# A change to a kernel

A Trainium2 kernel in raw Bass. Each change is traced through the code before it is run; then its result is given, and at the end why.

## The inputs

From the reference program:

~~~python
D_MODEL = 1024
BATCH = 1
SEQ = 512
DEPTH = 2
GRID_W = 64
CTX_LEN = 256
HEAD_DIM = 64
ATT_HEADS = (D_MODEL // 2) // HEAD_DIM
ATT_KV_HEADS = ATT_HEADS // 4
ATT_GROUP = ATT_HEADS // ATT_KV_HEADS
ATT_WIDTH = ATT_HEADS * HEAD_DIM
KV_WIDTH = ATT_KV_HEADS * HEAD_DIM
WINDOW = 128
BLOCK = 128
ROPE_BASE = 10000.0
RWKV_HEADS = (D_MODEL // 2) // HEAD_DIM
RWKV_WIDTH = RWKV_HEADS * HEAD_DIM
DECAY_LORA = 64
ICLR_LORA = 64
GATE_LORA = 128
MLP_HIDDEN = 4 * D_MODEL
N_EVEN = (DEPTH + 1) // 2
N_ODD = DEPTH // 2
NORM_EPS = 1e-6
GN_EPS = 64e-5
ATT_SPLITS = (ATT_WIDTH, KV_WIDTH, KV_WIDTH)
RWKV_SPLITS = (RWKV_WIDTH, RWKV_WIDTH, RWKV_WIDTH, DECAY_LORA, DECAY_LORA, ICLR_LORA, ICLR_LORA, GATE_LORA)
ATT_IN_WIDTH = ATT_WIDTH + 2 * KV_WIDTH
RWKV_IN_WIDTH = 3 * RWKV_WIDTH + 2 * DECAY_LORA + 2 * ICLR_LORA + GATE_LORA
AB_IN_WIDTH = ATT_IN_WIDTH + RWKV_IN_WIDTH
MIX_WIDTH = ATT_WIDTH + RWKV_WIDTH
F32 = jnp.float32
_drawn_inputs = setup_inputs
def setup_inputs(seed: int = 0) -> dict:
    key = jax.random.key(seed)
    ks = jax.random.split(key, 26)
    D = D_MODEL
    def nrm(k, shape, s):
        return jax.random.normal(k, shape, F32) * s
    return {
        'x': nrm(ks[0], (BATCH, SEQ, D), 1.0),
        'c': nrm(ks[1], (BATCH, D), 1.0),
        'ctx': nrm(ks[2], (BATCH, CTX_LEN, D), 1.0),
        'c_ctx': nrm(ks[3], (D,), 1.0),
        'mod_w': nrm(ks[4], (DEPTH, D, 6 * D), 0.5 * D ** -0.5),
        'mod_b': nrm(ks[5], (DEPTH, 6 * D), 0.02),
        'norm_g': 1.0 + nrm(ks[6], (DEPTH, 4, D), 0.02),
        'mlp_w1': nrm(ks[7], (DEPTH, D, MLP_HIDDEN), D ** -0.5),
        'mlp_w2': nrm(ks[8], (DEPTH, MLP_HIDDEN, D), MLP_HIDDEN ** -0.5),
        'ab_w_in': nrm(ks[9], (N_EVEN, D, AB_IN_WIDTH), D ** -0.5),
        'ab_w_out': nrm(ks[10], (N_EVEN, MIX_WIDTH, D), MIX_WIDTH ** -0.5),
        'att_sink': nrm(ks[11], (N_EVEN, ATT_HEADS), 0.5),
        'rwkv_mu': jax.random.uniform(ks[12], (N_EVEN, RWKV_IN_WIDTH), F32, 0.0, 1.0),
        'rwkv_w0': nrm(ks[13], (N_EVEN, 2, RWKV_WIDTH), 0.5),
        'rwkv_w2': nrm(ks[14], (N_EVEN, 2, DECAY_LORA, RWKV_WIDTH), 0.5 * DECAY_LORA ** -0.5),
        'rwkv_a0': nrm(ks[15], (N_EVEN, 2, RWKV_WIDTH), 0.5),
        'rwkv_a2': nrm(ks[16], (N_EVEN, 2, ICLR_LORA, RWKV_WIDTH), 0.5 * ICLR_LORA ** -0.5),
        'rwkv_g2': nrm(ks[17], (N_EVEN, GATE_LORA, RWKV_WIDTH), GATE_LORA ** -0.5),
        'rwkv_kk': 0.85 + nrm(ks[18], (N_EVEN, RWKV_WIDTH), 0.05),
        'rwkv_ka': 1.0 + nrm(ks[19], (N_EVEN, RWKV_WIDTH), 0.05),
        'rwkv_rk': nrm(ks[20], (N_EVEN, RWKV_HEADS, HEAD_DIM), 0.1),
        'rwkv_ln_w': 1.0 + nrm(ks[21], (N_EVEN, RWKV_WIDTH), 0.02),
        'rwkv_ln_b': nrm(ks[22], (N_EVEN, RWKV_WIDTH), 0.02),
        'conv_w_in': nrm(ks[23], (N_ODD, D, 3 * D), D ** -0.5),
        'conv_w': nrm(ks[24], (N_ODD, 3, D), 3.0 ** -0.5),
        'conv_w_out': nrm(ks[25], (N_ODD, D, D), D ** -0.5),
    }
def setup_inputs(seed=0):
    import zlib
    import numpy as np
    out = dict(_drawn_inputs(seed))
    spreads = {}
    factors = {'norm_g': 2.715,
     'att_sink': 64.0,
     'rwkv_w2': 2.894,
     'rwkv_kk': 61.21,
     'rwkv_ka': 2.758,
     'rwkv_ln_w': 38.814,
     'rwkv_ln_b': 34.924}
    for name, (base, spread) in spreads.items():
        noise = np.random.default_rng([zlib.crc32(name.encode()), seed]).standard_normal(out[name].shape)
        drawn = base * np.exp(spread * noise) if base else spread * noise
        out[name] = __import__('jax').numpy.asarray(drawn.astype(out[name].dtype))
    for name, factor in factors.items():
        out[name] = (out[name] * factor).astype(out[name].dtype)
    return out
~~~

## The kernel

This version passes the check below. Parts that the changes do not touch are left out, as marked.

~~~python
_PRM = [("modb0", 48), ("modb1", 48), ("g00", 8), ("g01", 8), ("g02", 8), ("g03", 8), ("g10", 8), ("g11", 8),
        ("g12", 8), ("g13", 8), ("mu", 15), ("w0", 8), ("a0", 8), ("kk", 4), ("ka", 4), ("rk", 4), ("lnw", 4),
        ("lnb", 4), ("cw", 24), ("sink", 8), ("c", 16)]
_CST = [("ident", 128), ("ones", 128), ("onesh", 128), ("scan", 768), ("upper", 64), ("upper_eq", 64), ("lower", 64),
        ("lvl1", 64), ("lvl1t", 64), ("eye64", 64), ("lvl", 5 * 64)]
_CSA = [("rot", 128), ("sel", 512), ("cos", 512), ("sin", 512), ("band_lo", 128), ("band_hi", 128)]
def _columns(table):
    at, out = 0, {}
    for name, n in table:
        out[name] = (at, n)
        at += n
    return out, at
# ... lines 13 to 39 left out
def build(nc, A):
# ... lines 41 to 45 left out
    MUL, ADD, SUB, MAX, MIN = ALU.mult, ALU.add, ALU.subtract, ALU.max, ALU.min
    P = 128
    T = A["x"].shape[2]
    C = A["ctx"].shape[2]
    KT = A["x"].shape[1]
    N = C + T
# ... lines 52 to 56 left out
    Q = 64
    G = 2 * N // P
    GD = N // P
    GC = C // P
# ... lines 61 to 71 left out
    def sb(stack, name, shape, dt=F32):
        return stack.enter_context(nc.sbuf_tensor(own(name), shape, dt))
    def sems(stack, *names):
        return [stack.enter_context(nc.semaphore(own(n))) for n in names]
# ... lines 76 to 92 left out
    psum = [top.enter_context(nc.psum_tensor(f"bank{i}", [P, 1024], F32)) for i in range(4)]
    def bank(i, lo=0, hi=512):
        return psum[i // 2][:, (i % 2) * 512 + lo:(i % 2) * 512 + hi]
    def K(name, lo=0, hi=None):
        a, n = cst_at[name]
        return cst[:, a + lo:a + (n if hi is None else hi)]
# ... lines 99 to 104 left out
    raw_loaded = sems(top, "raw_loaded0", "raw_loaded1")
    hi_ready = sems(top, "hi_ready0", "hi_ready1")
    split_ready = sems(top, "split_ready0", "split_ready1")
    mod_used = sems(top, "mod_used0", "mod_used1")
    tile_done = [sems(top, f"tile_done{s}0", f"tile_done{s}1") for s in range(2)]
    tile_free = [sems(top, f"tile_free{s}0", f"tile_free{s}1") for s in range(2)]
# ... lines 111 to 120 left out
    def keep_warm(n, out, width=512):
        for _ in range(n):
            nc.tensor.matmul(out[:, 0:width], K("ones"), cst[:, 0:width], start=True, stop=True)
# ... lines 124 to 131 left out
    def act_hi(act, n, W, up=0):
# ... lines 133 to 135 left out
        nc.scalar.activation(W[0][n % 2][:], raw[n % 2][:], ACT.Copy).then_inc(hi_ready[n % 2], 1)
# ... lines 137 to 172 left out
    with ExitStack() as st:
# ... lines 174 to 176 left out
        S = sems(st, "const_in", "x_in", "csig", "cs_ready", "mod_done", "mod_ready", "sq_ready", "sq_used",
# ... lines 178 to 181 left out
        with nc.Block() as block:
# ... lines 183 to 193 left out
            def _(act):
# ... lines 195 to 212 left out
                for k in range(KT):
# ... lines 214 to 220 left out
                    nc.scalar.activation(hT[0][:, k], f, ACT.Copy).then_inc(hhi_ready, 1)
# ... lines 222 to 267 left out
    with ExitStack() as st:
# ... lines 269 to 271 left out
        S = sems(st, "mus_ready", "pad_ready", "pad_used", "base_ready", "mixed", "dve_chain")
# ... lines 273 to 368 left out
    with ExitStack() as st:
        sq = [sb(st, f"ksq{i}", [P, N]) for i in range(2)]
        nrm = sb(st, "knorm", [P, PAIRS, N])
        S = sems(st, "ksq_ready", "knorm_sum", "knorm_used", "knorm_ready", "vt_done", "dve_chain")
        ksq_ready, knorm_sum, knorm_used, knorm_ready, vt_done, dve_chain = S
        with clear_then_block(S) as block:
# ... lines 375 to 377 left out
                    last = nc.tensor.transpose(psum[3][:, g * P:(g + 1) * P], kvT[:, 1, g * P:(g + 1) * P], K("ident"))
# ... lines 379 to 388 left out
            def _(act):
                for p in range(PAIRS):
                    act.wait_ge(knorm_sum, p + 1)
                    nc.scalar.activation(nrm[:, p, :], psum[1 + p % 2][:, 0:N], ACT.Sqrt).then_inc(knorm_used, 1)
# ... lines 393 to 408 left out
    NQ = T // P
    with ExitStack() as st:
# ... lines 411 to 420 left out
        S = sems(st, "sel_ready", "kd_done", "q_done", "kd_ready", "q_ready", "vs_ready", "s_done", "banded",
# ... lines 422 to 424 left out
        units = [(i, b, h) for i in range(2) for b in range(NQ) for h in range(2)]
# ... lines 426 to 434 left out
        with nc.Fori(0, 2) as kv:
            with clear_then_block(S) as block:
                @block.scalar
                def _(act):
# ... lines 439 to 441 left out
                    nc.scalar.activation(vS[:], vtok[:, :, bass.ds(kv * HD, HD)], ACT.Copy).then_inc(vs_ready, 1)
                    act.wait_ge(kd_done, 1)
                    nc.scalar.activation(kd[:, 0:C], psum[0][:, 0:C], ACT.Copy).then_inc(sel_ready, 1)
# ... lines 445 to 473 left out
                def _(pe):
                    pe.wait_ge(sel_ready, 1)
                    for lo, hi in ((0, C), (C, 512), (512, N)):
                        nc.tensor.matmul(psum[0][:, lo:hi], selS[:, 0, :], kvT[:, 0, lo:hi], start=True, stop=True)
                    for a, lo, hi in ((0, C, 512), (256, 512, N)):
                        last = nc.tensor.matmul(psum[1][:, a:a + hi - lo], selS[:, 1, :], kvT[:, 0, lo:hi],
# ... lines 480 to 485 left out
                    keep_warm(6, bank(6))
                    def scores(u):
                        i, b, h = units[u]
                        r = slice(h * HD, (h + 1) * HD)
                        lhs = qs[i][r, b * P:(b + 1) * P]
# ... lines 491 to 493 left out
                        t = psum[u % 2]
                        nc.tensor.matmul(t[:, 0:C], lhs, kd[r, 0:C], start=True, stop=True)
                        at = C + js[0] * P
                        n0 = min(len(js) * P, 512 - C)
                        last = nc.tensor.matmul(t[:, C:C + n0], lhs, kd[r, at:at + n0], start=True, stop=True)
                        if len(js) == 3:
                            last = nc.tensor.matmul(t[:, 512:512 + P], lhs, kd[r, at + n0:at + n0 + P], start=True,
                                                    stop=True)
                        last.then_inc(s_done, 1)
                    def products(u):
                        i, b, h = units[u]
# ... lines 505 to 516 left out
                    keep_warm(4, bank(6))
                    for u in range(NU):
                        if u in (1, 2):
                            keep_warm(2, bank(7))
# ... lines 521 to 524 left out
                        for c in range(4):
                            last = nc.tensor.transpose(transposed_at(u, c), pr[u % 2][:, c * P:(c + 1) * P],
                                                       K("ident"))
# ... lines 528 to 533 left out
                        if n == 5:
                            nc.tensor.transpose(transposed_at(u, 4), pr[u % 2][:, 4 * P:5 * P], K("ident"))\
# ... lines 536 to 539 left out
                    for i in range(2):
                        pe.wait_ge(o_ready, NU)
                        for b in range(NQ):
                            last = nc.tensor.transpose(bank(i, b * P, (b + 1) * P), oS[:, i, b, :], K("ident"))
                        last.then_inc(ot_done, 1)
                @block.vector
                def _(dve):
# ... lines 547 to 553 left out
                    nc.vector.tensor_tensor(tmp[0][:], psum[0][:, C:N], KA("cos"), MUL)
                    link(nc.vector.tensor_tensor(tmp[1][:], psum[1][:, 0:T], KA("sin"), MUL))
                    link(nc.vector.tensor_tensor(kd[:, C:N], tmp[0][:], tmp[1][:], ADD))
                    dve.sem_inc(kd_ready, 1)
                    for i in range(2):
# ... lines 559 to 561 left out
                        link(nc.vector.tensor_tensor(qs[i][:], tmp[0][:], tmp[1][:], ADD))
                        dve.sem_inc(q_ready, 1)
                    bands = [1]
                    def maximum(u):
                        i, b, h = units[u]
                        e, t = u % 4, psum[u % 2]
                        dve.wait_ge(s_done, u + 1)
                        for c, j in enumerate(keys(b)):
                            if j != b:
                                a = C + c * P
                                nc.vector.tensor_tensor(t[:, a:a + P], t[:, a:a + P],
                                                        KA("band_lo" if j < b else "band_hi"), ADD)\
# ... lines 574 to 576 left out
                        link(nc.vector.reduce_max(mx[:, e:e + 1], t[:, 0:width(u)], AX.X))
# ... lines 578 to 580 left out
                    def denominator(u):
                        e = u % 4
                        dve.wait_ge(exp_ready, 2 * u + 2)
                        link(nc.vector.tensor_tensor(den[:, e:e + 1], rs[:, e:e + 1], es[:, e:e + 1], ADD))
                        link(nc.vector.reciprocal(den[:, e:e + 1], den[:, e:e + 1]))
                    def output(u):
                        i, b, h = units[u]
# ... lines 588 to 595 left out
                        if u + 2 < NU:
                            maximum(u + 2)
                        if u >= 1:
                            output(u - 1)
                    output(NU - 1)
                    for i in range(2):
                        dve.wait_ge(ot_done, i + 1)
                        nc.vector.tensor_copy(attT[:, 2 * kv + i, :], bank(i))
    att_in.close()
# ... lines 605 to 611 stand in the diff
    vs = sb(drw, "vs", [P, 2, N])
    AR = sb(drw, "AR", [P, G, 2, P])
    bt = sb(drw, "bt", [P, 2, N])
    kt = sb(drw, "kt", [P, 2, N])
    PC = sb(drw, "PC", [P, NCH])
    def chunked(ap):
        return ap.rearrange("p (n t) -> p n t", t=Q)
    def tiled(ap):
        return ap.rearrange("p (g t) -> p g t", t=P)
    with nc.Fori(0, PAIRS) as p:
        with ExitStack() as st:
# ... lines 623 to 626 left out
            S = sems(st, "lw_in", "lora_done", "sig_ready", "cum_ready", "exc_ready", "exp_ready", "kp_ready",
                     "bb_ready", "vs_ready", "bsum_in", "bsum_done", "dve_chain")
            (lw_in, lora_done, sig_ready, cum_ready, exc_ready, exp_ready, kp_ready, bb_ready, vs_ready, bsum_in,
             bsum_done, dve_chain) = S
            with clear_then_block(S) as block:
# ... lines 632 to 635 left out
                def _(pe):
                    pe.wait_ge(lw_in, 16)
                    for kind in range(2):
                        for d in range(2):
                            r = slice(d * HD, (d + 1) * HD)
                            for lo, hi in ((0, 512), (512, N)):
                                last = nc.tensor.matmul(psum[2 * kind + d][:, lo:hi], lws[r, kind, :],
# ... lines 643 to 646 left out
                    keep_warm(4, bank(7))
                    pe.wait_ge(bsum_in, 1)
                    nc.tensor.matmul(bank(0), K("onesh"), bb[:, 0, 0:T], start=True, stop=True).then_inc(bsum_done, 1)
                    keep_warm(1, bank(7))
                @block.scalar
                def _(act):
                    for kind, (dst, bias) in enumerate(((sg, "w0"), (al, "a0"))):
                        for d in range(2):
                            act.wait_ge(lora_done, 2 * kind + d + 1)
                            nc.scalar.activation(dst[:, d, :], psum[2 * kind + d][:, 0:N], ACT.Sigmoid,
                                                 bias=prm[:, bass.ds(prm_at[bias][0] + 4 * d + p, 1)])\
                                .then_inc(sig_ready, 1)
                    nc.scalar.activation(vs[:, 0, :], vT[:, p, :], ACT.Copy)
                    nc.scalar.activation(kkS[:], kkT[:, p, :], ACT.Copy)
                    nc.scalar.activation(rS[:], rT[:, p, :], ACT.Copy).then_inc(vs_ready, 1)
                    act.wait_ge(vs_ready, 1)
                    nc.scalar.activation(vs[:, 1, 0:C], vs[:, 0, 0:C][:, ::-1], ACT.Copy)
                    nc.scalar.activation(vs[:, 1, C:N], vs[:, 0, C:N][:, ::-1], ACT.Copy).then_inc(vs_ready, 1)
# ... lines 665 to 678 left out
                def _(dve):
                    link = Chain(dve, dve_chain)
                    dve.wait_ge(sig_ready, 2)
                    nc.vector.tensor_tensor_scan(cum[:, 0, :], K("scan"), sg[:, 0, :], 0.0, MUL, ADD)
                    nc.vector.tensor_tensor_scan(cum[:, 1, :][:, ::-1], K("scan"), sg[:, 1, :][:, ::-1], 0.0, MUL,
                                                 ADD).then_inc(cum_ready, 1)
                    ka = prm[:, bass.ds(prm_at["ka"][0] + p, 1)]
                    link(nc.vector.tensor_scalar(oka[:], ka, -1.0, 1.0, MUL, ADD))
                    dve.wait_ge(sig_ready, 4)
                    link(nc.vector.tensor_scalar(kp[:], al[:], ka, oka[:], MUL, ADD))
# ... lines 689 to 696 left out
                    ordered(kt, lambda o, rd, d: nc.vector.tensor_tensor(o, rd(kp[:, d, :]), rd(Pn[:, d, :]), MUL))
                    dve.wait_ge(bb_ready, 1)
                    link(ordered(bt, lambda o, rd, d: nc.vector.tensor_tensor(o, rd(bb[:, d, :]), rd(Pn[:, d, :]), MUL)))
                    dve.wait_ge(exp_ready, 2)
                    dve.wait_ge(vs_ready, 2)
                    nc.vector.tensor_tensor(AR[:, GC:GD, 1, :], tiled(rS[:]), tiled(Pp[:, 0, C:N]), MUL)
                    nc.vector.tensor_tensor(AR[:, GD + GC:G, 1, :], tiled(rS[:][:, ::-1]),
# ... lines 704 to 707 left out
                    link(nc.vector.tensor_tensor(bb[:, 1, 0:T], kp[:, 0, C:N], kp[:, 1, C:N], ADD))
# ... lines 709 to 712 left out
                    for d, n0, n1, rd in ((0, 0, GD, lambda ap: ap[:, 0:N]),
                                          (1, GD, GD + GC, lambda ap: ap[:, 0:C][:, ::-1]),
                                          (1, GD + GC, G, lambda ap: ap[:, C:N][:, ::-1])):
                        nc.vector.scalar_tensor_tensor(AR[:, n0:n1, 0, :], tiled(rd(kkS[:])), -1.0,
                                                       tiled(rd(Pv[:, d, :])), MUL, MUL)
                    dve.wait_ge(bsum_done, 1)
                    nc.vector.tensor_tensor(vT[:, p, C:N], bank(0), vT[:, p, C:N], MUL)
        with ExitStack() as st:
            att_, btt, ktt, vtt = (sb(st, n, [P, G, P]) for n in ("at_tok", "b_tok", "k_tok", "v_tok"))
            LT, X, XT, W1, MT = (sb(st, n, [P, 2 * G, Q]) for n in ("LT", "X", "XT", "W1", "MT"))
            RBT, RKT = (sb(st, n, [P, 4 * (GD - GC), Q]) for n in ("RBT", "RKT"))
# ... lines 724 to 734 stand in the diff
            NBT = 3
            def half(i):
                return slice(i * Q, (i + 1) * Q)
            def is_lat(g):
                return g % GD >= GC
            def lat(k):
                return k - 2 * GC * (1 + k // (2 * GD))
            def lat_blocks(b):
                ks = [2 * g + h for g in range(4 * b, 4 * b + 4) for h in range(2) if is_lat(g)]
# ... lines 744 to 749 stand in the diff
                return bank((2 * b + 1, 6 + b % 2)[c], 0, 4 * Q)
            def of_chunks(t, b):
                return t[:, 8 * b:8 * b + 8, :].rearrange("p (g c) j -> p g c j", c=2)
            def by_head(t, k0, k1):
                return t[:, k0:k1, :].rearrange("p (g h) j -> p h g j", h=2)
            with clear_then_block(S) as block:
                @block.sync
                def _(sp):
                    with sp.Fori(0, TURNS) as t:
                        for s in range(2):
                            n = S_MOD + s
                            sp.wait_ge(mod_used[n % 2], TURNS * p + t + nth(n))
# ... lines 762 to 770 stand in the diff
                                       kt[:, g // GD, (g % GD) * P:(g % GD + 1) * P],
                                       vs[:, g // GD, (g % GD) * P:(g % GD + 1) * P])[i]
# ... lines 773 to 826 stand in the diff
                            k = 2 * g + h
                            nc.tensor.matmul(bank(2 * b, (k - 8 * b) * Q, (k - 8 * b + 1) * Q)[half(c)],
                                             MT[half(c), k, :], vtt[half(c), g, h * Q:(h + 1) * Q], start=True,
                                             stop=True)
                        for g, h, c in units(b):
                            k, n = 2 * g + h, 2 * g + c
                            last = nc.tensor.matmul(by_chunk(n, b)[half(h)],
# ... lines 834 to 853 stand in the diff
                            n, at = ND * d + s, (s - C // Q) * Q
                            for h in range(2):
                                nc.tensor.matmul(bank(2 + d, at, at + Q)[half(h)], Z[half(h), d, s, :],
                                                 AR[half(h), n // 2, 1, half(n % 2)], start=True, stop=True)
                    def own_out(s):
                        for d in range(2):
                            n = ND * d + s
                            g, c = n // 2, n % 2
                            at = (4 * d + (s - C // Q) // 2) * Q
                            for h in range(2):
                                o = bank(4 + c, at, at + Q)[half(h)]
                                nc.tensor.matmul(o, U[half(c), 2 * g + h, :], RBT[half(c), lat(2 * g + h), :],
                                                 start=True, stop=False)
                                last = nc.tensor.matmul(o, vtt[half(c), g, h * Q:(h + 1) * Q],
                                                        RKT[half(c), lat(2 * g + h), :], start=False, stop=True)
                        return last
                    for s in range(ND):
                        pe.wait_ge(z_ready, s + 1)
                        for d in range(2):
                            n = ND * d + s
                            for h in range(2):
                                at = (2 * (s % 2) + d) * Q
                                last = nc.tensor.matmul(bank(6 + h, at, at + Q)[half(n % 2)], E[half(h), n, :],
                                                        Z[half(h), d, s, :], start=True, stop=True)
# ... lines 878 to 881 left out
                        for d in range(2):
                            n = ND * d + s
                            g, c = n // 2, n % 2
                            for h in range(2):
                                last = nc.tensor.matmul(bank(s % 2, d * Q, (d + 1) * Q)[half(h)],
                                                        btt[half(c), g, h * Q:(h + 1) * Q], U[half(c), 2 * g + h, :],
# ... lines 888 to 893 left out
                        pe.wait_ge(mod_used[s], TURNS * p + (S_IN // 2 + TURNS))
                    pe.wait_ge(z_ready, ND + 1)
                    for t in range(TURNS):
                        for s in range(2):
                            for m in range(2):
                                at = 4 * t + 2 * s + m
                                last = nc.tensor.matmul(bank(0, at, at + 1),
                                                        msum[s][:, 256 * t + m * P:256 * t + (m + 1) * P],
                                                        K("ones", 0, 1), start=True, stop=True)
# ... lines 903 to 914 stand in the diff
                        for c in range(2):
                            i = nc.scalar.activation(of_chunks(E, b)[:, :, c, :],
                                                     chunk_bank(b, c).rearrange("p (g j) -> p g j", j=Q), ACT.Copy)
# ... lines 918 to 933 stand in the diff
                            n = S_MOD + s
                            r = raw[n % 2]
                            pool.wait_ge(raw_loaded[n % 2], 16 * TURNS * p + 16 * t + 16 * (n // 2 + 1))
                            nc.gpsimd.tensor_tensor(r[:], r[:], cs[:, :, 0].unsqueeze(2).to_broadcast([P, KT, 256]),
                                                    MUL).then_inc(mprod_ready, 1)
                            for i, w in enumerate((4, 2)):
                                pool.wait_ge(mprod_ready, 6 * t + (3 * s + i + 1))
                                nc.gpsimd.tensor_tensor(r[:, 0:w, :], r[:, 0:w, :], r[:, w:2 * w, :], ADD)\
                                    .then_inc(mprod_ready, 1)
                            pool.wait_ge(mprod_ready, 6 * t + (3 * s + 3))
                            nc.gpsimd.tensor_tensor(msum[s][:, bass.ds(256 * t, 256)], r[:, 0, :], r[:, 1, :], ADD)\
                                .then_inc(mod_used[n % 2], 1)
                @block.vector
                def _(dve):
                    link = Chain(dve, dve_chain)
                    def wide(name, n, lo=0, hi=None):
                        return K(name, lo, hi).unsqueeze(1).to_broadcast([P, n, Q])
                    def wide2(name, n):
                        return K(name).unsqueeze(1).unsqueeze(1).to_broadcast([P, 2, n, Q])
# ... lines 953 to 986 stand in the diff
                        nc.vector.tensor_copy(F[:, k, :], cols(2 * b, b))
                        for c in range(2):
                            i = nc.vector.tensor_tensor(of_chunks(GP, b)[:, :, c, :],
                                                        chunk_bank(b, c).rearrange("p (g j) -> p g j", j=Q),
                                                        PC[:, k].rearrange("p (g c) -> p g c", c=2)[:, :, c]
                                                        .unsqueeze(2).to_broadcast([P, 4, Q]), MUL)
                        i.then_inc(fg_ready, 1)
                    dve.wait_ge(fg_ready, NBT)
                    dve.sem_inc(z_ready, 1)
                    for s in range(ND):
                        for d in range(2):
                            n = ND * d + s
                            i = nc.vector.scalar_tensor_tensor(Z[:, d, s + 1, :], Z[:, d, s, :], PC[:, n:n + 1],
                                                               GP[:, n, :], MUL, ADD)
# ... lines 1001 to 1003 left out
                        uf = [t[half(c), :, :].rearrange("p (d g h) v -> p d g h v", d=2, h=2)[:, :, s // 2, :, :]
                              for t in (U, F)]
                        up_ = psum[3][half(c), :].rearrange("p (h w) -> p h w", h=2)[:, :, 2 * Q * c:2 * Q * c + 2 * Q]
                        nc.vector.tensor_tensor(uf[0], up_.rearrange("p h (d v) -> p d h v", d=2), uf[1], ADD)\
                            .then_inc(u_ready, 1)
                        dve.wait_ge(zp_done, s + 1)
                        for d in range(2):
                            n = ND * d + s
                            i = nc.vector.scalar_tensor_tensor(Z[:, d, s + 1, :], bank(c, d * Q, (d + 1) * Q),
                                                               PC[:, n:n + 1], Z[:, d, s + 1, :], MUL, ADD)
# ... lines 1014 to 1016 left out
                    own_ = psum[2][:, :].rearrange("p (c d s j) -> p d s c j", c=2, d=2, j=Q)
                    for d in range(2):
# ... lines 1019 to 1021 left out
                        else:
                            link(nc.vector.tensor_tensor(y, bank(3), y, ADD))
                        y4 = y.rearrange("p (s c j) -> p s c j", c=2, j=Q)
                        link(nc.vector.tensor_tensor(y4, own_[:, d], y4, ADD))
                    nc.vector.tensor_copy(rT[:, p, :], yS[:])
                    dve.wait_ge(mod_done, 1)
                    nc.vector.tensor_tensor(mod[:, bass.ds(4 * TURNS * p + 16, 4 * TURNS)], bank(0, 0, 4 * TURNS),
                                            prm[:, bass.ds(4 * TURNS * p + 16, 4 * TURNS)], ADD)
# ... lines 1030 to 1033 left out
    with ExitStack() as st:
# ... lines 1035 to 1037 left out
        S = sems(st, "g2_in", "mean_done", "yc_ready", "gsq_ready", "var_done", "root_ready", "yn_ready", "ys_ready",
                 "gate_done", "o_ready", "hi_made", "dve_chain", "lo_made")
        (g2_in, mean_done, yc_ready, gsq_ready, var_done, root_ready, yn_ready, ys_ready, gate_done, o_ready, hi_made,
         dve_chain, lo_made) = S
        with clear_then_block(S) as block:
# ... lines 1043 to 1046 left out
            def _(pe):
                for i in range(PAIRS):
                    nc.tensor.matmul(bank(i), K("onesh"), rT[:, i, :], start=True, stop=True).then_inc(mean_done, 1)
# ... lines 1050 to 1053 left out
                for i in range(PAIRS):
                    pe.wait_ge(gsq_ready, i + 1)
                    nc.tensor.matmul(bank(i), K("onesh"), sq[i % 2][:], start=True, stop=True).then_inc(var_done, 1)
            @block.scalar
            def _(act):
# ... lines 1059 to 1063 left out
                nc.scalar.activation(h[0][:, 0:PAIRS, :], attT, ACT.Copy).then_inc(hi_made, 1)
# ... lines 1065 to 1074 left out
                for i in range(PAIRS):
                    act.wait_ge(o_ready, i + 1)
                    nc.scalar.activation(h[0][:, PAIRS + i, :], rT[:, i, :], ACT.Copy).then_inc(hi_made, 1)
            @block.vector
            def _(dve):
                link = Chain(dve, dve_chain)
                for i in range(PAIRS):
                    dve.wait_ge(mean_done, i + 1)
                    nc.vector.scalar_tensor_tensor(rT[:, i, :], bank(i), -1.0 / HD, rT[:, i, :], MUL, ADD)\
# ... lines 1084 to 1088 left out
                for i in range(PAIRS):
                    dve.wait_ge(ys_ready, i + 1)
                    link(nc.vector.tensor_tensor(rT[:, i, :], rT[:, i, :], vT[:, i, C:N], ADD))
# ... lines 1092 to 1134 left out
    def norms(layer, g_post, gate_tile, g_pre=None, pre_layer=None, pre_tile=None):
        with ExitStack() as st:
# ... lines 1137 to 1139 left out
            S = sems(st, "sq_ready", "sq_used", "root_ready", "x_ready", "hf_ready", "hs_ready", "hhi_ready", "hf_used",
                     "dve_chain", "out_done")
            sq_ready, sq_used, root_ready, x_ready, hf_ready, hs_ready, hhi_ready, hf_used, dve_chain, out_done = S
            rounds = 2 if g_pre else 1
            pre_at = 48 * pre_layer + pre_tile if g_pre else None
            with clear_then_block(S) as block:
                @block.scalar
                def _(act):
                    for r in range(rounds):
                        for k in range(KT):
                            i = r * KT + k
                            if r:
                                act.wait_ge(x_ready, k + 1)
# ... lines 1153 to 1158 left out
                    if rounds == 1:
                        for k in range(KT):
                            act.wait_ge(x_ready, k + 1)
# ... lines 1162 to 1164 left out
                    for k in range(KT):
# ... lines 1166 to 1170 left out
                        nc.scalar.activation(h[0][:, k], f[:], ACT.Copy).then_inc(hhi_ready, 1)
# ... lines 1172 to 1178 left out
                def _(dve):
# ... lines 1180 to 1186 left out
                    for k in range(KT):
                        link(nc.vector.tensor_tensor(yb[:, k, :], yb[:, k, :], rst[0][:], MUL))
                        nc.vector.scalar_tensor_tensor(x[:, k, :], yb[:, k, :], nsc[:, 2, k:k + 1], x[:, k, :], MUL, ADD)\
                            .then_inc(x_ready, 1)
# ... lines 1191 to 1205 left out
    def mlp(n0, last_phase):
        with ExitStack() as st:
# ... lines 1208 to 1210 left out
            S = sems(st, "sq_ready", "hid_hi", "hid_ready", "dve_chain")
            sq_ready, hid_hi, hid_ready, dve_chain = S
            NB = 32
            with clear_then_block(S) as block:
# ... lines 1215 to 1234 left out
                def _(act):
                    act_hi(act, n0, W)
                    act_hi(act, n0 + 1, W)
                    def quarter(up, ahead):
                        for j in range(8):
                            n = n0 + j
                            if j < 4:
                                for m in range(2):
# ... lines 1243 to 1247 left out
                                    nc.scalar.activation(hid[0][:, t], sq[t % 2][:], ACT.Copy).then_inc(hid_hi, 1)
# ... lines 1249 to 1285 left out
    with ExitStack() as st:
# ... lines 1287 to 1289 left out
        S = sems(st, "u_ready", "c1_ready", "cv_ready", "chi_ready", "cv_used", "dve_chain")
        u_ready, c1_ready, cv_ready, chi_ready, cv_used, dve_chain = S
        dense(S_CIN, 12, lambda t: gates[:, t, :] if t < 2 * KT else u[:, t - 2 * KT, 1:T + 1], W, h)
        with clear_then_block(S) as block:
# ... lines 1294 to 1308 left out
            def _(act):
                for k in range(KT):
# ... lines 1311 to 1316 left out
                    nc.scalar.activation(h[0][:, k], cv[k % 2][:], ACT.Copy).then_inc(chi_ready, 1)
# ... lines 1318 to 1329 left out
def kernel(**inputs):
# ... lines 1331 to 1335 left out
    T, C, D = v["x"].shape[1], v["ctx"].shape[1], v["x"].shape[2]
# ... lines 1337 to 1365 left out
    at, n = _columns(_PRM)
# ... lines 1367 to 1383 left out
~~~

## The check

Each version is built for the chip and then run in the instruction-level simulator with its race detector on. The run must end, and the outputs must be finite and agree with the reference within bounds. A version can fail by a data race, a semaphore race, a deadlock, NaN or inf, wrong values, a read of memory that it has not written, or a refusal by the build. The simulator fills memory that was never written with NaN and refuses most reads of bytes that still belong to an earlier tile.

## Change 1, to the kernel above

~~~diff
--- before.py
+++ after.py
@@ -605,7 +605,7 @@
     NCH = 2 * N // Q
     ND = N // Q
     TURNS = (S_OUT - S_MOD) // PAIRS // 2
-    WARM = 256
+    WARM = 0
     LVL = 5
     drw = ExitStack()
     lws = sb(drw, "lws", [P, 2, P])
@@ -724,11 +724,12 @@
             yS = sb(st, "yS", [P, T])
             Z = sb(st, "Z", [P, 2, ND + 1, Q])
             F, E, GP, U = LT, X, MT, W1
-            S = sems(st, "t_done", "t_ready", "pb_done", "pk_done", "l_done", "pb_used", "pk_used", "l_used",
-                     "xt0_ready", "x_ready", "w_done", "w_ready", "xx_done", "me_done", "me_ready", "fg_done", "fg_ready",
+            S = sems(st, "t_done", "t_ready", "pk_done", "lt_done", "l_done", "rb_done", "pk_used", "lt_used",
+                     "l_used", "rb_used", "x0_ready", "x0t_done", "xt0_ready", "x_ready", "xt_ready", "tr_done", "w_done", "w_ready", "xx_done", "me_done", "me_ready", "fg_done", "fg_ready",
                      "u_done", "u_ready", "zp_done", "z_ready", "y_done", "dve_chain", "pool_chain", "mprod_ready",
                      "mod_done")
-            (t_done, t_ready, pb_done, pk_done, l_done, pb_used, pk_used, l_used, xt0_ready, x_ready, w_done, w_ready,
+            (t_done, t_ready, pk_done, lt_done, l_done, rb_done, pk_used, lt_used, l_used, rb_used, x0_ready, x0t_done,
+             xt0_ready, x_ready, xt_ready, tr_done, w_done, w_ready,
              xx_done, me_done, me_ready, fg_done, fg_ready, u_done, u_ready, zp_done, z_ready, y_done, dve_chain,
              pool_chain, mprod_ready, mod_done) = S
             msum = [t[:].rearrange("p d n -> p (d n)") for t in (kt, vs)]
@@ -744,6 +745,8 @@
                 return ks[0], ks[-1] + 1
             def units(b):
                 return [(g, h, c) for g in range(4 * b, 4 * b + 4) for h in range(2) for c in range(2)]
+            def by_rows(b):
+                return [(g, c, h) for g in range(4 * b, 4 * b + 4) for c in range(2) for h in range(2)]
             def cols(i, b):
                 return bank(i).rearrange("p (k j) -> p k j", j=Q)
             def chunk_bank(b, c):
@@ -762,9 +765,22 @@
                             sp_load(sp, n + 2, 2 * TURNS * p + 2 * t)
                 @block.tensor
                 def _(pe):
+                    def transposes(src, b, out):
+                        for g in range(4 * b, 4 * b + 4):
+                            at = (g - 4 * b) * P
+                            i = nc.tensor.transpose(out[:, at:at + P],
+                                                    src[:, 2 * g:2 * g + 2, :].rearrange("p k j -> p (k j)"),
+                                                    K("ident"))
+                        return i
+                    def first_transposes(b):
+                        pe.wait_ge(x0_ready, b + 1)
+                        if b:
+                            pe.wait_ge(xt0_ready, b)
+                        transposes(X, b, bank(5)).then_inc(x0t_done, 1)
                     for b in range(NBT):
                         if b:
                             pe.wait_ge(l_used, b)
+                            pe.wait_ge(rb_used, b)
                         for i in range(4):
                             for g in range(4 * b, 4 * b + 4):
                                 src = (AR[:, g, 0, :], bt[:, g // GD, (g % GD) * P:(g % GD + 1) * P],
@@ -773,54 +789,72 @@
                                 last = nc.tensor.transpose(bank(i, (g - 4 * b) * P, (g - 4 * b + 1) * P), src,
                                                            K("ident"))
                         last.then_inc(t_done, 1)
-                        for kk_, (src, tile, done, used) in enumerate(((bt, 2, pb_done, pb_used),
-                                                                      (kt, 3, pk_done, pk_used))):
-                            if b:
-                                pe.wait_ge(used, b)
-                            for g, h, c in units(b):
-                                at = 512 * h + (g - 4 * b) * P
-                                w = 2 if is_lat(g) else 1
-                                t0 = (g % GD) * P + c * Q
-                                last = nc.tensor.matmul(psum[tile][half(c), at:at + w * Q],
-                                                        src[half(h), g // GD, t0:t0 + Q], AR[half(h), g, 0:w, half(c)],
-                                                        start=True, stop=True)
-                            last.then_inc(done, 1)
+                        if b:
+                            pe.wait_ge(pk_used, b)
+                        for g, h, c in units(b):
+                            at = 512 * h + (g - 4 * b) * P
+                            w = 2 if is_lat(g) else 1
+                            t0 = (g % GD) * P + c * Q
+                            last = nc.tensor.matmul(psum[3][half(c), at:at + w * Q], kt[half(h), g // GD, t0:t0 + Q],
+                                                    AR[half(h), g, 0:w, half(c)], start=True, stop=True)
+                        last.then_inc(pk_done, 1)
+                        if b:
+                            pe.wait_ge(lt_used, b)
+                        for g, c, h in by_rows(b):
+                            t0, at = (g % GD) * P + c * Q, (2 * (g - 4 * b) + c) * Q
+                            last = nc.tensor.matmul(bank(4, at, at + Q)[half(h)], bt[half(h), g // GD, t0:t0 + Q],
+                                                    AR[half(h), g, 0, half(c)], start=True, stop=True)
+                        last.then_inc(lt_done, 1)
                         pe.wait_ge(t_ready, b + 1)
-                        for g, h, c in units(b):
-                            t0, at = (g % GD) * P + c * Q, (g - 4 * b) * Q
-                            last = nc.tensor.matmul(bank(h, at, at + Q)[half(c)], AR[half(h), g, 0, half(c)],
+                        for g, c, h in by_rows(b):
+                            t0, at = (g % GD) * P + c * Q, (2 * (g - 4 * b) + c) * Q
+                            last = nc.tensor.matmul(bank(0, at, at + Q)[half(h)], AR[half(h), g, 0, half(c)],
                                                     bt[half(h), g // GD, t0:t0 + Q], start=True, stop=True)
                         last.then_inc(l_done, 1)
-                        keep_warm(1, bank(2))
-                    pe.wait_ge(pb_used, NBT)
+                        for g, c, h in by_rows(b):
+                            if is_lat(g):
+                                t0, at = (g % GD) * P + c * Q, (g - 4 * b) * Q
+                                last = nc.tensor.matmul(bank(2 + h, at, at + Q)[half(c)],
+                                                        bt[half(h), g // GD, t0:t0 + Q], AR[half(h), g, 1, half(c)],
+                                                        start=True, stop=True)
+                        last.then_inc(rb_done, 1)
+                        if b:
+                            first_transposes(b - 1)
+                        keep_warm(1, bank(1))
                     pe.wait_ge(pk_used, NBT)
-                    keep_warm(5, bank(6))
-                    pe.wait_ge(l_used, NBT)
+                    keep_warm(4, bank(6))
+                    first_transposes(NBT - 1)
+                    pe.wait_ge(rb_used, NBT)
+                    pe.wait_ge(xt0_ready, NBT)
                     for lv in range(LVL):
                         for b in range(NBT):
-                            pe.wait_ge(x_ready, NBT * lv + b + 1)
+                            if lv:
+                                pe.wait_ge(x_ready, NBT * (lv - 1) + b + 1)
+                            for g, c, h in by_rows(b):
+                                n, at = 2 * g + c, (g - 4 * b) * Q
+                                last = nc.tensor.matmul(bank(2 * b + h, at, at + Q)[half(c)], LT[half(h), n, :],
+                                                        X[half(h), n, :], start=True, stop=True)
+                            last.then_inc(w_done, 1)
+                            if WARM:
+                                keep_warm(1, bank(6), WARM)
+                        for b in range(NBT):
+                            pe.wait_ge(w_ready, NBT * lv + b + 1)
                             for g, h, c in units(b):
                                 k = 2 * g + h
                                 last = nc.tensor.matmul(bank(2 * b, (k - 8 * b) * Q, (k - 8 * b + 1) * Q)[half(c)],
-                                                        LT[half(c), k, :], X[half(c), k, :], start=True, stop=True)
-                            last.then_inc(w_done, 1)
-                            keep_warm(1, bank(6), WARM)
-                        for b in range(NBT):
-                            pe.wait_ge(w_ready, NBT * lv + b + 1)
-                            for i in range(1 if lv == LVL - 1 else 0, 2):
-                                for g, h, c in units(b):
-                                    k = 2 * g + h
-                                    lhs, rhs = ((XT, W1), (W1, XT))[i]
-                                    last = nc.tensor.matmul(
-                                        bank(2 * b + i, (k - 8 * b) * Q, (k - 8 * b + 1) * Q)[half(c)],
-                                        lhs[half(c), k, :], rhs[half(c), k, :], start=True, stop=True)
+                                                        W1[half(c), k, :], XT[half(c), k, :], start=True, stop=True)
                             last.then_inc(xx_done, 1)
-                            keep_warm(1, bank(6), WARM)
+                            if WARM:
+                                keep_warm(1, bank(6), WARM)
+                        if lv < LVL - 1:
+                            for b in range(NBT):
+                                pe.wait_ge(xt_ready, NBT * lv + b + 1)
+                                transposes(XT, b, bank(2 * b + 1)).then_inc(tr_done, 1)
                     def by_chunk(n, b):
                         at = (n // 2 - 4 * b) * Q
                         return chunk_bank(b, n % 2)[:, at:at + Q]
                     for b in range(NBT):
-                        pe.wait_ge(x_ready, NBT * LVL + b + 1)
+                        pe.wait_ge(xt_ready, NBT * (LVL - 1) + b + 1)
                         if b == 2:
                             pe.wait_ge(me_ready, 1)
                         for g, h, c in units(b):
@@ -834,20 +868,25 @@
                                                     att_[half(c), g, h * Q:(h + 1) * Q], XT[half(c), k, :],
                                                     start=True, stop=True)
                         last.then_inc(me_done, 1)
+                        keep_warm(1, bank(2 * (b + 1) % 6), 256)
                     for b in range(NBT):
-                        pe.wait_ge(me_ready, NBT)
-                        if b == 2:
-                            pe.wait_ge(fg_ready, 1)
+                        pe.wait_ge(me_ready, b + 1)
                         for g, h, c in units(b):
                             k = 2 * g + h
                             nc.tensor.matmul(bank(2 * b, (k - 8 * b) * Q, (k - 8 * b + 1) * Q)[half(c)],
                                              XT[half(c), k, :], F[half(c), k, :], start=True, stop=True)
+                        if b == 0:
+                            pe.wait_ge(me_ready, NBT)
+                        if b == 2:
+                            pe.wait_ge(fg_ready, 1)
                         for g, h, c in units(b):
                             n = 2 * g + c
                             last = nc.tensor.matmul(by_chunk(n, b)[half(h)],
                                                     ktt[half(c), g, h * Q:(h + 1) * Q],
                                                     vtt[half(c), g, h * Q:(h + 1) * Q], start=True, stop=True)
                         last.then_inc(fg_done, 1)
+                        if b < 2:
+                            keep_warm(1, bank(2 * (b + 1)), 256)
                     pe.wait_ge(fg_ready, NBT)
                     def state_out(s):
                         for d in range(2):
@@ -903,12 +942,23 @@
                     last.then_inc(mod_done, 1)
                 @block.scalar
                 def _(act):
+                    def first_xt(b):
+                        act.wait_ge(x0t_done, b + 1)
+                        nc.scalar.activation(XT[:, 8 * b:8 * b + 8, :], cols(5, b), ACT.Copy).then_inc(xt0_ready, 1)
                     for b in range(NBT):
                         act.wait_ge(t_done, b + 1)
                         for i, dst in enumerate((att_, btt, ktt, vtt)):
                             j = nc.scalar.activation(dst[:, 4 * b:4 * b + 4, :],
                                                      bank(i).rearrange("p (g c) -> p g c", c=P), ACT.Copy)
                         j.then_inc(t_ready, 1)
+                        if b:
+                            first_xt(b - 1)
+                    first_xt(NBT - 1)
+                    for lv in range(LVL - 1):
+                        for b in range(NBT):
+                            act.wait_ge(tr_done, NBT * lv + b + 1)
+                            nc.scalar.activation(X[:, 8 * b:8 * b + 8, :], cols(2 * b + 1, b), ACT.Copy)\
+                                .then_inc(x_ready, 1)
                     for b in range(NBT):
                         act.wait_ge(me_done, b + 1)
                         nc.scalar.activation(F[:, 8 * b:8 * b + 8, :], cols(2 * b, b), ACT.Copy)
@@ -918,16 +968,6 @@
                         i.then_inc(me_ready, 1)
                 @block.gpsimd
                 def _(pool):
-                    for b in range(NBT):
-                        k = slice(8 * b, 8 * b + 8)
-                        pool.wait_ge(pb_used, b + 1)
-                        nc.gpsimd.tensor_tensor(XT[:, k, :], LT[:, k, :],
-                                                K("lvl1t").unsqueeze(1).to_broadcast([P, 8, Q]), MUL)\
-                            .then_inc(pool_chain, 1)
-                        pool.wait_ge(pool_chain, b + 1)
-                        nc.gpsimd.tensor_tensor(XT[:, k, :], XT[:, k, :],
-                                                K("eye64").unsqueeze(1).to_broadcast([P, 8, Q]), ADD)\
-                            .then_inc(xt0_ready, 1)
                     pool.wait_ge(pk_done, NBT)
                     with pool.Fori(0, TURNS) as t:
                         for s in range(2):
@@ -953,34 +993,39 @@
                     nc.vector.memset(Z[:, :, 0, :], 0.0)
                     for b in range(NBT):
                         k0, k1 = lat_blocks(b)
-                        for tile, done, used, lt, rt in ((2, pb_done, pb_used, LT, RBT), (3, pk_done, pk_used, MT, RKT)):
-                            pp = psum[tile][:, :].rearrange("p (h g j) -> p h g j", h=2, j=P)
-                            g0, g1 = k0 // 2 - 4 * b, k1 // 2 - 4 * b
-                            dve.wait_ge(done, b + 1)
-                            nc.vector.tensor_tensor(by_head(rt, lat(k0), lat(k1 - 1) + 1), pp[:, :, g0:g1, Q:P],
-                                                    wide2("upper_eq", g1 - g0), MUL)
-                            nc.vector.tensor_tensor(by_head(lt, 8 * b, 8 * b + 8), pp[:, :, :, 0:Q], wide2("upper", 4),
-                                                    MUL).then_inc(used, 1)
+                        g0, g1 = k0 // 2 - 4 * b, k1 // 2 - 4 * b
+                        k = slice(8 * b, 8 * b + 8)
+                        pp = psum[3][:, :].rearrange("p (h g j) -> p h g j", h=2, j=P)
+                        dve.wait_ge(pk_done, b + 1)
+                        nc.vector.tensor_tensor(by_head(RKT, lat(k0), lat(k1 - 1) + 1), pp[:, :, g0:g1, Q:P],
+                                                wide2("upper_eq", g1 - g0), MUL)
+                        nc.vector.tensor_tensor(by_head(MT, 8 * b, 8 * b + 8), pp[:, :, :, 0:Q], wide2("upper", 4),
+                                                MUL).then_inc(pk_used, 1)
+                        dve.wait_ge(lt_done, b + 1)
+                        nc.vector.tensor_tensor(LT[:, k, :], cols(4, b), wide("upper", 8), MUL).then_inc(lt_used, 1)
                         dve.wait_ge(l_done, b + 1)
-                        link(nc.vector.tensor_tensor(by_head(X, 8 * b, 8 * b + 8),
-                                                     psum[0][:, :].rearrange("p (h w) -> p h w", h=2)[:, :, 0:4 * Q]
-                                                     .rearrange("p h (g j) -> p h g j", j=Q), wide2("lvl1", 4), MUL))
+                        link(nc.vector.tensor_tensor(X[:, k, :], cols(0, b), wide("lvl1", 8), MUL))
                         dve.sem_inc(l_used, 1)
-                        dve.wait_ge(xt0_ready, b + 1)
-                        nc.vector.tensor_tensor(X[:, 8 * b:8 * b + 8, :], X[:, 8 * b:8 * b + 8, :], wide("eye64", 8),
-                                                ADD).then_inc(x_ready, 1)
+                        nc.vector.tensor_tensor(X[:, k, :], X[:, k, :], wide("eye64", 8), ADD).then_inc(x0_ready, 1)
+                        dve.wait_ge(rb_done, b + 1)
+                        rb = psum[1][:, :].rearrange("p (h w) -> p h w", h=2)[:, :, g0 * Q:g1 * Q]\
+                            .rearrange("p h (g j) -> p h g j", j=Q)
+                        nc.vector.tensor_tensor(by_head(RBT, lat(k0), lat(k1 - 1) + 1), rb,
+                                                wide2("upper_eq", g1 - g0), MUL).then_inc(rb_used, 1)
                     for lv in range(LVL):
                         for b in range(NBT):
                             dve.wait_ge(w_done, NBT * lv + b + 1)
-                            nc.vector.tensor_tensor(W1[:, 8 * b:8 * b + 8, :], cols(2 * b, b),
-                                                    wide("lvl", 8, lv * Q, (lv + 1) * Q), MUL).then_inc(w_ready, 1)
+                            ww = psum[b][:, :].rearrange("p (h w) -> p h w", h=2)[:, :, 0:4 * Q]\
+                                .rearrange("p h (g j) -> p h g j", j=Q)
+                            m = K("lvl", lv * Q, (lv + 1) * Q).unsqueeze(1).unsqueeze(1).to_broadcast([P, 2, 4, Q])
+                            nc.vector.tensor_tensor(by_head(W1, 8 * b, 8 * b + 8), ww, m, MUL).then_inc(w_ready, 1)
                         for b in range(NBT):
                             k = slice(8 * b, 8 * b + 8)
+                            if lv == 0:
+                                dve.wait_ge(xt0_ready, b + 1)
                             dve.wait_ge(xx_done, NBT * lv + b + 1)
-                            if lv < LVL - 1:
-                                nc.vector.tensor_tensor(X[:, k, :], X[:, k, :], cols(2 * b, b), ADD)
-                            nc.vector.tensor_tensor(XT[:, k, :], XT[:, k, :], cols(2 * b + 1, b), ADD)\
-                                .then_inc(x_ready, 1)
+                            nc.vector.tensor_tensor(XT[:, k, :], XT[:, k, :], cols(2 * b, b), ADD)\
+                                .then_inc(xt_ready, 1)
                     for b in range(NBT):
                         k = slice(8 * b, 8 * b + 8)
                         dve.wait_ge(fg_done, b + 1)
~~~

### Trace

1. The hunks in order.
 - `WARM = 0`.
 - Semaphores: `pb_*` go; `lt_*`, `rb_*`, `x0_ready`, `x0t_done`, `xt_ready`, `tr_done` come.
 - `by_rows(b)` is added.
 - PE, first phase: transposes to banks 0-3, kt products in psum[3] (banks 6, 7), LT in bank 4, L in bank 0, RB in banks 2 and 3, X transposed into bank 5, `keep_warm(1, bank(1))`.
 - PE, levels: w in banks 2b and 2b+1, xx in bank 2b, transposes of XT in bank 2b+1.
 - PE, me and fg loops: changed waits, new `keep_warm` on banks 2, 4, 0 and on 2, 4.
 - ACT: `first_xt` and the X copies. Pool: the XT computation is removed. DVE: new masks and level sums.

2. Sizes: N = 768, GD = 6, GC = 2, G = 12, NBT = 3, LVL = 5. `bank(i)` is half of `psum[i // 2]`. Eight semaphores come and two go, which is small against the 256 on the core, of which some are reserved; the total in use cannot be formed because lines are left out.

3. Layout of LT and X. `bank(4, at, at + Q)[half(h)]` with `at = (2 * (g - 4 * b) + c) * Q` puts heads on rows and index n = 2g+c along the free axis. `cols(4, b)` and `cols(0, b)` read eight blocks of 64 in that order. The w matmul reads `LT[half(h), n, :]` and `X[half(h), n, :]`, which agrees. Its output goes to bank 2b+h, rows `half(c)`; `ww` views psum[b] as (h, 512), takes 256 columns and stores by head, so W1 gets k = 2g+h on rows c. xx then uses `W1[half(c), k]` and `XT[half(c), k]`. The layouts match.

4. Does a transpose join the two layouts? The source `X[:, 2g:2g+2, :]` has rows (h, i) and columns (c, j). Its transpose has rows (c, j) and columns (h, i), which is XT at k = 2g+h. The reverse holds for `transposes(XT, ...)`. XT gains W1ᵀXT = (X·W1)ᵀ, and X is its transpose, so the removed separate update of X is replaced.

5. RBT: b=0 has g 2,3 (k 4..7, lat 0..3), b=1 has g 4,5 (k 8..11, lat 4..7), b=2 has g 8..11 (k 16..23, lat 8..15). g0:g1 is 2:4, 0:2, 0:4, the same columns that `is_lat(g)` lets the matmuls write. RBT has 16 blocks. No unwritten PSUM is read here.

6. First-phase order. At b=1 PE waits `l_used` 1 and `rb_used` 1 before rewriting banks 0-3; ACT's reads of those banks closed with `t_ready` 1 before L. `pk_used` 1 covers psum[3] and `lt_used` 1 covers bank 4. `keep_warm(1, bank(1))` follows `t_ready`, after ACT's read of bank 1; DVE does not read that bank there. Could `first_transposes(0)` deadlock? PE issues it after `t_ready` 2; ACT copies b=1 before `first_xt(0)`, and `x0_ready` 1 needs only PE's b=0 products. Bank 5 is reused behind `xt0_ready` b. The chain makes progress, also at b=2 and in the tail.

7. Removed Pool block: its waits were `pb_used` and its own chain. Pool still waits `pk_done` 3 before the products that end in `msum` (kt and vs). PE's transposes and kt matmuls precede that increment, and matmuls complete in program order, so the overlay is ordered.

8. Level entry. PE waits `pk_used` 3, `x0_ready` 3, `rb_used` 3, `xt0_ready` 3. `rb_used` follows the LT, L and X operations on DVE's FIFO, so banks 0 to 4 are free; bank 5 was read by `first_xt`. LT, X and XT are written under those names first.

9. A middle trip, lv=2, b=1: `x_ready` 5 is ACT's copy for lv=1, b=1. Its source, bank 3, and DVE's read of bank 2 are both finished, since `xt_ready` 5 preceded the transpose. Writing W1 raises `w_ready` 8, after DVE read banks 2 and 3, so xx may rewrite bank 2. DVE waits `xx_done` 8 before changing XT, after PE read it. At lv=0 DVE also waits `xt0_ready`. At lv=4 no transpose is issued and the me loop waits 12+b+1, against a final count of 15.

10. Row tiles: w alternates h within a (g, c) pair, with input rows h and output bank 2b+h, so different row tiles write different banks. LT and L write rows `half(h)`, a different quadrant pair for each h. No collision arises between these TensorE writes.

11. The me loop, b=0. PE waits `xt_ready` 13, writes banks 0, 1 and 6, increments `me_done`, then runs `keep_warm(1, bank(2 * (b + 1) % 6), 256)`. Python evaluates (2·1) % 6 = 2, so 256 columns of bank 2 are overwritten on all partitions. Who still needs bank 2? The xx at lv=4, b=1 wrote `bank(2 * b, ...)` = bank 2, and DVE reads it in `XT[:, k, :], cols(2 * b, b), ADD`, which raises `xt_ready` to 14. PE has waited only for 13. Between that wait and `keep_warm` there is no other wait: `if b == 2: pe.wait_ge(me_ready, 1)` does not apply. The wait for 14 stands at the start of the b=1 trip, after the overwrite.

12. Might another edge order them? `w_ready` 14 is DVE's earlier read of banks 2 and 3, before xx. `xx_done` 14 lets DVE begin but does not hold PE. Nothing says that DVE's addition has finished. The Trainium skill's PSUM page says that a TensorE write and a VectorE read of one bank and quadrant at once are a collision, not arbitrated. The b=1 trip repeats the fault: `keep_warm` on bank 4, PE at `xt_ready` 14, DVE's read of bank 4 raising 15. At b=2 bank 0 is safe: ACT's F copy of it closed with `me_ready` 1.

13. The fg loop: b=0 waits `me_ready` 1 for F and bank 0, then `me_ready` 3 before the chunk banks. Its `keep_warm` on banks 2 and 4 follows `me_ready` 3, so ACT has read them. Bank 6 at b=2 waits `fg_ready` 1. F and E overlay LT and X after PE's last reads. This part is ordered.

14. Weighing: algebra, layouts and progress hold, and no never-written memory is read. The only fault found is step 11, an unordered PE write against a DVE read of bank 2, then of bank 4. The 32 small matmuls before `keep_warm` may let DVE finish in time, leaving values right, but the access stays unordered on every schedule and a race detector should report it. The forecast is a data race.

Verdict before the run: it fails with a data race (chance of passing: 9 in 100).

### Result

The version failed with a data race.

~~~text
PsumBankConflict: PSUM bank conflict (core 0): PE WRITE(bank1) and the earlier DVE READ(bank1) both use PSUM bank 2, partitions 0-31, and nothing orders them: the earlier instruction is DVE instruction #396 and engine PE is only synchronized with DVE instructions through #395.
Prior Instruction I-3797 : DVE TensorTensor wait:S[xx_done]>=14 out=[dt.float32@XT_set+512:[[1536, 128], [1, 512]]] in=[dt.float32@XT_set+512:[[1536, 128], [1, 512]], dt.float32@bank1_set:[[1024, 128], [1, 512]]] op=AluOpType.add  update:S[xt_ready]++1
Current Instruction I-3164 :  PE Matmult out=[dt.float32@bank1_set:[[1024, 128], [1, 256]]] in=[dt.float32@cst_set:[[1856, 128], [1, 256]], dt.float32@cst_set+128:[[1856, 128], [1, 128]]] start_tensor_calc=True stop_tensor_calc=True tile_size=(128, 128) tile_position=(0, 0) 
~~~

## Trying a fix

Step 11 found this fault: PE's 256-column write to `bank1` is `keep_warm` at b=0 on bank 2. DVE #396, waiting `xx_done` 14, still reads it; PE has only `xt_ready` 13. Odd banks 3, 5, 1 were already released; this also cures the b=1 write to bank 4.

~~~diff
--- before.py
+++ after.py
@@ -869,5 +869,5 @@
                                                     start=True, stop=True)
                         last.then_inc(me_done, 1)
-                        keep_warm(1, bank(2 * (b + 1) % 6), 256)
+                        keep_warm(1, bank((2 * b + 3) % 6), 256)
                     for b in range(NBT):
                         pe.wait_ge(me_ready, b + 1)
~~~

The new targets are banks 3, 5 and 1. DVE's last reads of 3 and 5 ended before `w_ready` 14 and 15, ACT's before `x_ready` 11 and 12; PE waited for all of these. ACT's read of bank 1 closed with `me_ready` 1, awaited at b=2. No count or space changes. The remaining risk is a fault later in the run, in values or ordering, that the first stop hid; the recounted layouts and waits make it small. Chance of passing: 87 in 100.

The patched version passed the check.

The run confirms that, with the warming matmuls on banks 3, 5 and 1, nothing in the me loop races and the values agree; the patched version was not run on a chip. It cures the fault: the warming write no longer touches a bank whose product DVE has still to read. It adds no wait and gives up nothing, as each warming matmul keeps its place and its 256 columns. The printed code shows no other place to mend.

## Why change 1 failed

The deciding rule is in the PSUM page of the Trainium skill and in the message: a TensorE write and a VectorE read of one bank and quadrant must be ordered. Before the change no warming matmul stood in the me loop, and each block's products came after that block's own wait at the head of its trip. The page says hardware does not arbitrate and colliding reads return wrong data, so a chip is exposed whenever timing makes them meet; an early write would also destroy the unread product (not run).

The trace in hindsight. Step 11 decided it, and step 12 closed the alternative edges correctly. Recounted: 16 + 16 = 32 matmuls precede the first warming one, and the final `xt_ready` is 15. The repeat named in step 12, bank 4 at b=1, is real by the same count, but the failing run stopped at bank 2; the patched version moves both. The pass supports steps 3 to 10, whose lines it keeps, and step 13, whose `keep_warm` in the fg loop stands unchanged. Step 2 rightly formed no semaphore total, since lines are left out.

To carry over. When a dummy matmul is added to keep TensorE busy, treat it as a real write of its bank: work out the bank index per trip and check that the last reader of that bank is ordered before the dummy matmul, directly or through other waits; a wait at the start of the next trip comes too late.
